# A change to a kernel

A Trainium2 kernel in Tile. Each change is traced through the code before it is run; then its result is given, and at the end why.

## The inputs

From the reference program:

~~~python
D_MODEL = 1024
BATCH = 1
SEQ = 1024
DEPTH = 2
CHUNK = 64
POOL_WINDOWS = (2, 4, 8, 16)
POOL_GROUPS = len(POOL_WINDOWS)
D_POOL = D_MODEL // 2
POOL_GW = D_POOL // POOL_GROUPS
D_CONV = D_MODEL // 2
CONV_WIDTH = 31
D_IN_EVEN = D_POOL + 2 * D_CONV
D_MIX_EVEN = D_POOL + D_CONV
SGU_LEN = 2 * CHUNK
SGU_HEADS = 4
D_SGU = D_MODEL
SGU_HD = D_SGU // SGU_HEADS
D_FF = 2816
FFN_CONV_WIDTH = 3
N_EVEN = (DEPTH + 1) // 2
N_ODD = DEPTH // 2
EPS = 1e-6
kernel_name = "pool_conformer_sgu_convffn_hybrid"
_first_inputs = setup_inputs
~~~

The reference program's inputs, by name, type and shape:

~~~text
x: float32 [1, 1024, 1024]
ev_w_in: float32 [1, 1024, 1536]
ev_pool_w: float32 [1, 4, 128, 128]
ev_pool_scale: float32 [1, 512]
ev_conv_w: float32 [1, 31, 512]
ev_conv_b: float32 [1, 512]
ev_cn_g: float32 [1, 512]
ev_cn_b: float32 [1, 512]
ev_w_out: float32 [1, 1024, 1024]
od_w_in: float32 [1, 1024, 2048]
od_vn_g: float32 [1, 1024]
od_vn_b: float32 [1, 1024]
od_w_s: float32 [1, 4, 128, 128]
od_b_s: float32 [1, 4, 128]
od_w_out: float32 [1, 1024, 1024]
ffn_w_up: float32 [2, 1024, 5632]
ffn_conv_w: float32 [2, 3, 5632]
ffn_conv_b: float32 [2, 5632]
ffn_w_down: float32 [2, 2816, 1024]
mix_norm_g: float32 [2, 1024]
ffn_norm_g: float32 [2, 1024]
final_norm_g: float32 [1024]
~~~

## The kernel

This version passes the check below. Parts that the changes do not touch are left out, as marked.

~~~python
from contextlib import ExitStack, contextmanager, nullcontext
import numpy as np
import concourse.bass as bass
import concourse.tile as tile
from concourse import mybir
from concourse._compat import with_exitstack
from concourse.masks import make_identity
F32 = mybir.dt.float32
F32R = mybir.dt.float32r
BF16 = mybir.dt.bfloat16
AF = mybir.ActivationFunctionType
ALU = mybir.AluOpType
PSUM = bass.MemoryType.PSUM
P = 128
D = 1024
S = 1024
HS = S // 2
KT = D // P
DP = 512
WINDOWS = (2, 4, 8, 16)
CW = 31
DFF = 2816
NF = DFF // P
NB = 2
PAD = 32
NSIDE = (9, 6, 8, 12)
LEAD = 6
LN0 = (36, 10, 4)
# ... lines 29 to 35 stand in the diff
for _name, _w in (
    ("mix_g", 2 * KT),
    ("ffn_g", 2 * KT),
    ("fin_g", KT),
    ("pool_scale", 4),
    ("conv_w", 4 * CW),
    ("conv_b", 4),
    ("cn_g", 4),
    ("cn_b", 4),
    ("vn_g", KT),
    ("vn_b", KT),
    ("fconv_w", 2 * 3 * 2 * NF),
    ("fconv_b", 2 * 2 * NF),
):
    COLS[_name] = _n
    _n += _w
NCOLS = _n
@with_exitstack
def trunk_kernel(ctx: ExitStack, tc: tile.TileContext, a: dict, out: bass.AP):
    nc = tc.nc
    xT, cols_d = a["xT"], a["cols"]
    const = ctx.enter_context(tc.tile_pool(name="const", bufs=1))
    xpool = ctx.enter_context(tc.tile_pool(name="xpool", bufs=1))
    actp = ctx.enter_context(tc.tile_pool(name="actp", bufs=28))
    npool = ctx.enter_context(tc.tile_pool(name="npool", bufs=2))
    tiny = ctx.enter_context(tc.tile_pool(name="tiny", bufs=2))
    now = {}
    @contextmanager
    def stage(name, psum):
        with (
            tc.tile_pool(name=name, bufs=1, reuse_waits="tile") as mp,
            tc.tile_pool(name=f"ps_{name}", bufs=psum, space=PSUM, reuse_waits="tile") as pp,
        ):
            now.update(mp=mp, pp=pp)
            yield mp
    def ps(name):
        return now["pp"].tile([P, HS], F32, tag="pp", name=name)
    def ps2(name):
        return [ps(f"{name}_{h}") for h in range(2)]
    def width(h):
        return HS if h < 2 else HS // 2
    def half(h):
        lo = h * HS if h < 2 else HS + (h - 2) * HS // 2
        return slice(lo, lo + width(h))
    pend = []
    def later(n, fn):
        pend.append([n, fn])
    def tick(n=1):
        for p in pend:
            p[0] -= n
        while True:
            due = [p for p in pend if p[0] <= 0]
            if not due:
                return
            pend.remove(due[0])
            due[0][1]()
    zero = const.tile([P, HS], BF16, name="zero")
    nc.vector.memset(zero, 0.0)
# ... lines 94 to 105 left out
    nc.scalar.activation(table, ones, AF.Sigmoid)
# ... lines 107 to 109 left out
    def col(name, i):
        c = COLS[name] + i
        return cols[:, c : c + 1]
    def split(src, H, L, leng=None):
        made = nc.scalar.copy(H, src)
        (leng or nc.gpsimd).tensor_tensor(L, src, H.bitcast(F32), op=ALU.subtract)
        return made
    def load_split(src_ap, shape, name, leng=None):
        mp = now["mp"]
        raw = mp.tile(shape, F32, tag="wr", name=f"r_{name}", bufs=2)
        nc.sync.dma_start(raw, src_ap)
        H = mp.tile(shape, F32R, tag="wh", name=f"H_{name}", bufs=4)
        L = mp.tile(shape, F32R, tag="wh", name=f"L_{name}", bufs=4)
        split(raw, H, L, leng)
        return H, L
    def wtile(w_d, name, leng=None):
        return load_split(w_d, [P, KT, P], name, leng=leng)
    def mm3(outs, wH, wL, xs, first, last):
        for o, (xH, xL) in zip(outs, xs):
            nc.tensor.matmul(o, wH, xH, start=first, stop=False)
            nc.tensor.matmul(o, wH, xL, start=False, stop=False)
        for o, (xH, xL) in zip(outs, xs):
            nc.tensor.matmul(o, wL, xH, start=False, stop=last)
        tick(sum(o.shape[-1] for o in outs) / HS)
    def gemm_half(o, W, act, h, ks=range(KT)):
        for k in ks:
            mm3([o], W[0][:, k], W[1][:, k], [act[k][h]], k == 0, k == KT - 1)
    def gemm(W, act, name):
        pt = ps2(f"p_{name}")
        for k in range(KT):
            mm3(pt, W[0][:, k], W[1][:, k], act[k], k == 0, k == KT - 1)
        return pt
    def gemm_pair(Ws, act, name):
        pts = [[None, None] for _ in range(2)]
        for h in range(2):
            for i in range(2):
                pts[i][h] = ps(f"p_{name}{i}_{h}")
                gemm_half(pts[i][h], Ws[i], act, h)
        return pts
    def token_sums(st, srcs):
        for tb in range(srcs[0].shape[-1] // P):
            for i, s in enumerate(srcs):
# ... lines 152 to 158 left out
    def rstd(st, n, scale, name):
        v = tiny.tile([P, n], F32, tag="v", name=f"v_{name}")
        nc.vector.tensor_scalar(v, st[:, :n], scale, EPS, op0=ALU.mult, op1=ALU.add)
        r = tiny.tile([P, n], F32, tag="r", name=f"r_{name}")
        nc.gpsimd.tensor_tensor(r, v, mhalf[:, :n], op=ALU.pow)
        return r
    def bcast(r, name):
        st = ps(f"bc_{name}")
        n = r.shape[-1]
# ... lines 168 to 176 left out
    x = [xpool.tile([P, S], F32, name=f"x{k}") for k in range(KT)]
    class Norm:
        def __init__(self, gname, goff, name, pool=npool, tags=("acc", "sq")):
            self.g, self.off, self.name, self.pool, self.tags = gname, goff, name, pool, tags
            self.acc = [{} for _ in range(4)]
        def feed(self, k, h, eng=nc.vector):
            n = f"{self.name}{k}{h}"
            acc = self.acc[h]
            sq = self.pool.tile([P, width(h)], F32, tag=self.tags[eng in acc], name=f"sq_{n}", bufs=2)
            nc.scalar.activation(sq, x[k][:, half(h)], AF.Square)
            if eng in acc:
                eng.tensor_tensor(acc[eng], acc[eng], sq, op=ALU.add)
            else:
                acc[eng] = sq
        def apply(self, h, fn, d0, d1):
            n = f"{self.name}{h}"
            def stats():
                st = ps(f"st_{n}")
                token_sums(st, list(self.acc[h].values()))
                r = rstd(st, width(h) // P, 1.0 / D, n)
                later(d1, lambda: fn(h, bcast(r, n)))
            later(d0, stats)
        def to(self, act):
            def fn(h, rb):
                for k in range(KT):
                    hf = npool.tile([P, HS], F32, tag="hf", name=f"hf_{self.name}{k}{h}", bufs=3)
                    nc.vector.scalar_tensor_tensor(
                        hf, x[k][:, half(h)], col(self.g, self.off + k), rb, op0=ALU.mult, op1=ALU.mult
                    )
                    H, L = act_half(act, k, h)
                    split(hf, H, L, nc.vector if k % 2 == 0 else nc.gpsimd)
            return fn
    def new_act(n):
        return [[None, None] for _ in range(n)]
    def act_half(act, k, h):
        t = actp.tile([P, 2, HS], F32R, tag="act", name=f"act{k}{h}")
        act[k][h] = [t[:, i] for i in range(2)]
        return act[k][h]
    def out_proj(w_d, act, nxt, fin, name, order=range(KT)):
        for h in range(2):
            for m in range(KT):
                W = wtile(w_d[m], f"{name}{m}_{h}")
                o = ps(f"po_{name}{h}{m}")
                for i, k in enumerate(order):
                    mm3([o], W[0][:, k], W[1][:, k], [act[k][h]], i == 0, i == KT - 1)
# ... lines 222 to 251 stand in the diff
                nc.gpsimd.tensor_tensor(s2, s1, a11, op=ALU.subtract)
            if p == 7:
                s3, s4 = self.sums
# ... lines 255 to 371 stand in the diff
                raws = []
                for part in range(2):
                    r = buf("raw", [P, KT, P], F32, f"r_u{layer}_{part}_{j}")
                    nc.sync.dma_start(r, a["w_up"][layer, part * NF + j])
                    raws.append(r)
# ... lines 377 to 508 stand in the diff
        for c in range(4):
            nc.gpsimd.memset(gl[c][:, :PAD], 0.0)
        y = [[None, None] for _ in range(4)]
        def conv(c, h, acc):
            def src(k):
                o = PAD + h * HS - (CW - 1 - k)
                return gl[c][:, o : o + HS]
            def w(k):
                return col("conv_w", c * CW + k)
            n = f"{c}{h}"
            nc.scalar.activation(acc, src(CW - 1), AF.Identity, bias=col("conv_b", c), scale=w(CW - 1))
            side = None
            for k in range(NSIDE[c]):
                pr = mp.tile([P, HS], F32, tag="pr" if k else "side", name=f"pr{n}_{k}", bufs=2)
                nc.scalar.activation(pr, src(k), AF.Copy, scale=w(k))
                if side is None:
                    side = pr
                else:
                    nc.gpsimd.tensor_tensor(side, side, pr, op=ALU.add)
            for k in range(CW - 2, NSIDE[c] - 1, -1):
                yield nc.vector.scalar_tensor_tensor(acc, src(k), w(k), acc, op0=ALU.mult, op1=ALU.add)
            if h == 0:
                y[c][0] = mp.tile([P, HS], F32, tag="y", name=f"y{c}0", bufs=4)
            else:
                y[c][1] = gl[c][:, PAD + HS :]
            nc.vector.tensor_tensor(y[c][h], acc, side, op=ALU.add)
        def convs(a_, b_, lead=0):
            runs = [conv(*i, ps("pc%d%d" % i)) for i in (a_, b_)]
            for step in range(lead):
                ins = next(runs[0])
            with tc.issue_after(ins.ins) if lead else nullcontext():
                while runs:
                    runs = [r for r in runs if next(r, None) is not None]
        n0 = [Norm("mix_g", 0, "n0"), Norm("mix_g", 0, "n0", mp, ("side", "pr"))]
        h0 = new_act(KT)
        rb = [mp.tile([P, HS], F32, tag="y", name=f"rb{h}", bufs=4) for h in range(2)]
        warm = ps("warm")
        for i in range(WARM):
            nc.tensor.matmul(warm[:, :P], ident, ident, start=True, stop=True)
        first = []
        for h in range(2):
            src = a["ev_in"][4 + 4 * h]
            raw = mp.tile([P, KT, P], F32, tag="wr", name=f"r_first{h}", bufs=2)
            W = [mp.tile([P, KT, P], F32R, tag="wh", name=f"{i}_first{h}", bufs=4) for i in "HL"]
            first.append(W)
            step = 4 if h else 2
            for lo in range(0, KT, step):
                ks = slice(lo, lo + step)
                nc.sync.dma_start(raw[:, ks], src[:, ks])
                last_split = split(raw[:, ks], W[0][:, ks], W[1][:, ks], nc.vector)
                if not h:
                    for k in range(lo, lo + step):
                        nc.sync.dma_start(x[k][:, half(0)], xT[k * P : (k + 1) * P, half(0)])
            if h:
                for k in range(KT):
                    nc.sync.dma_start(x[k][:, half(1)], xT[k * P : (k + 1) * P, half(1)])
        nc.scalar.dma_start(cols, cols_d)
        nc.sync.dma_start(pw, a["pool_w"].rearrange("g c d -> c g d"))
        for h in range(2):
            for k in range(KT):
                xk, g = x[k][:, half(h)], g0[:, k : k + 1]
                H, L = act_half(h0, k, h)
                made = nc.scalar.activation(H, xk, AF.Copy, scale=g)
                nc.vector.scalar_tensor_tensor(L, xk, g, H.bitcast(F32), op0=ALU.mult, op1=ALU.subtract)
        p0 = []
        def have_rb(h, p):
            nc.scalar.copy(rb[h], p)
            if h == 1:
                glu(0, *p0)
        for h in range(2):
            with tc.issue_after((made if h else last_split).ins):
                for k in range(KT):
                    n0[h].feed(k, h, nc.gpsimd if k % 2 and not h else nc.vector)
            n0[h].apply(h, have_rb, N0LAG[h], 3)
        def w_in(f):
            return wtile(a["ev_in"][f], f"win{f}")
        def glu(c, pv, pg):
            for h in range(2):
                g = gl[c][:, PAD + h * HS : PAD + (h + 1) * HS]
                nc.vector.tensor_tensor(g, pg[h], rb[h], op=ALU.mult)
                nc.scalar.activation(g, g, AF.Sigmoid)
                (nc.gpsimd if c else nc.vector).tensor_tensor(g, g, rb[h], op=ALU.mult)
                nc.vector.tensor_tensor(g, pv[h], g, op=ALU.mult)
# ... lines 592 to 595 left out
        def pool_group(g, delay):
            w = WINDOWS[g]
            n = HS + 16
            pz = gemm(w_in(g), h0, f"za{g}")
            pa = actp.tile([P, S], F32, tag="act", name=f"pa{g}")
            for h in range(2):
                u = npool.tile([P, n], F32, tag="hf", name=f"u{g}{h}", bufs=3)
                if h == 0:
                    nc.gpsimd.memset(u[:, :16], 0.0)
                else:
                    nc.vector.tensor_tensor(u[:, :16], pz[0][:, HS - 16 :], rb[0][:, HS - 16 :], op=ALU.mult)
                nc.vector.tensor_tensor(u[:, 16:], pz[h], rb[h], op=ALU.mult)
                s, width = u, 1
                while width < w:
                    t = npool.tile([P, n], F32, tag="acc", name=f"s{g}{h}_{width}")
                    lo = 16 - w + 2 * width
                    nc.gpsimd.tensor_tensor(t[:, lo:], s[:, lo:], s[:, lo - width : n - width], op=ALU.add)
                    s, width = t, 2 * width
                lo = 16
# ... lines 615 to 619 left out
            def mix():
# ... lines 621 to 623 left out
                H, L = [actp.tile([P, S], F32R, tag="act", name=f"ya{i}{g}") for i in "HL"]
# ... lines 625 to 631 left out
        def ln(h, d):
            acc = None
            def center():
# ... lines 635 to 638 left out
                for c in range(4):
# ... lines 640 to 643 left out
                    else:
                        sq = npool.tile([P, HS], F32, tag="sq", name=f"lsq{c}{h}", bufs=2)
# ... lines 646 to 653 left out
            def swish(r):
                rb = bcast(r, f"ln{h}")
                for c in range(4):
# ... lines 657 to 659 left out
                    sg = npool.tile([P, HS], F32, tag="hf", name=f"ysg{c}{h}", bufs=3)
                    nc.scalar.activation(sg, yt, AF.Sigmoid, bias=b)
                    nc.vector.scalar_tensor_tensor(yt, yt, b, sg, op0=ALU.add, op1=ALU.mult)
                    H, L = act_half(yb, c, h)
# ... lines 664 to 668 left out
        def wout(m, ks, name):
            src = a["ev_out"][m : m + 2, :, ks].rearrange("m p k c -> p m k c")
            return load_split(src, [P, 2, 4, P], name)
        def out_ya():
            for m in range(KT):
                if m % 2 == 0:
                    W = wout(m, slice(0, 4), f"evoa{m}")
# ... lines 676 to 680 left out
        def out_yb(h):
            for m in range(KT):
                if m % 2 == 0:
                    W = wout(m, slice(4, 8), f"evob{m}{h}")
# ... lines 685 to 711 left out
    with stage("mix1", 8) as mp:
        bias = mp.tile([P, KT, P], F32, name="bias")
        ws = mp.tile([P, 4, P], F32, name="ws")
        def spatial_weights():
            bs = mp.tile([P, 4, P], F32, tag="wr", name="bs", bufs=2)
# ... lines 717 to 722 left out
            pt = ps("rows")
# ... lines 724 to 726 left out
            for j in range(KT):
                q = slice(j // 2 * P, (j // 2 + 1) * P)
                nc.vector.scalar_tensor_tensor(
                    bias[:, j], pt[:, q], col("vn_b", j), bs[:, j // 2], op0=ALU.mult, op1=ALU.add
                )
        u = []
        def evict_u(j, pt):
            ut = actp.tile([P, S], F32, tag="act", name=f"ut{j}")
            for h in range(2):
                nc.scalar.activation(ut[:, half(h)], pt[h], AF.Gelu)
            u.append(ut)
        Ws = [wtile(a["od_u"][j], f"odu{j}") for j in range(2)]
        for j, pt in enumerate(gemm_pair(Ws, h2, "odu")):
            evict_u(j, pt)
        later(8, spatial_weights)
        for j in range(2, KT):
            evict_u(j, gemm(wtile(a["od_u"][j], f"odu{j}"), h2, f"odu{j}"))
        v = [[None, None] for _ in range(2)]
        def gate_in(h):
            for ch in range(2):
                pts = [ps(f"pv{h}{ch}_{i}") for i in range(4)]
                for k2 in range(4):
                    src = a["od_in"][k2 * 2 * P : (k2 + 1) * 2 * P, D + ch * HS : D + (ch + 1) * HS]
                    H, L = load_split(src.rearrange("(k p) c -> p k c", p=P), [P, 2, HS], f"wv{h}{ch}{k2}")
                    for kk in range(2):
                        k = 2 * k2 + kk
                        aH, aL = h2[k][h]
                        for n in range(4):
                            o = pts[n]
                            tn = slice(n * P, (n + 1) * P)
                            nc.tensor.matmul(o, aH[:, tn], H[:, kk], start=k == 0, stop=False)
                            nc.tensor.matmul(o, aH[:, tn], L[:, kk], start=False, stop=False)
                            nc.tensor.matmul(o, aL[:, tn], H[:, kk], start=False, stop=k == KT - 1)
                            tick()
                vt = mp.tile([P, 4, HS], F32, tag="v", name=f"v{h}{ch}", bufs=3)
# ... lines 762 to 764 left out
            st = tiny.tile([P, 4, 2, 6], F32, tag="bst", name=f"bst{h}", bufs=1)
            mv = tiny.tile([P, 4, 2], F32, tag="bmv", name=f"bmv{h}", bufs=1)
# ... lines 767 to 770 left out
            ve = tiny.tile([P, 4], F32, tag="v", name=f"ve{h}")
            nc.vector.tensor_scalar(ve, mv[:, :, 1], 1.0, EPS, op0=ALU.mult, op1=ALU.add)
            vr = tiny.tile([P, 4], F32, tag="r", name=f"vr{h}")
            nc.gpsimd.tensor_tensor(vr, ve, mhalf, op=ALU.pow)
            for ch in range(2):
                for n in range(4):
                    vt = v[h][ch][:, n]
                    nc.vector.tensor_scalar(
                        vt, vt, mv[:, n, 0:1], vr[:, n : n + 1], op0=ALU.subtract, op1=ALU.mult
                    )
        uv = new_act(KT)
        def spatial(h, j):
            pt = ps(f"psv{h}{j}")
# ... lines 784 to 787 left out
            nc.vector.scalar_tensor_tensor(
                sv, sv, col("vn_g", j), bias[:, j : j + 1].broadcast_to([P, 4, P]), op0=ALU.mult, op1=ALU.add
            )
            ut = u[j][:, half(h)]
            nc.vector.tensor_tensor(ut, pt, ut, op=ALU.mult)
            H, L = act_half(uv, j, h)
            split(ut, H, L, nc.vector if j % 2 == 0 else nc.gpsimd)
        gate_in(0)
        for j in range(KT):
            later(28 + 4 * j, lambda j=j: spatial(0, j))
        gate_in(1)
        tick(1000)
        for j in range(KT):
            later(28 + 4 * j, lambda j=j: spatial(1, j))
        n3 = Norm("ffn_g", KT, "n3")
        h3 = new_sets()
        out_proj(a["od_out"], uv, n3, first_sets(n3, h3), "odo")
    n4 = Norm("fin_g", 0, "n4")
    def final(h, rb):
        def store(k):
            xk = x[k][:, half(h)]
            nc.vector.scalar_tensor_tensor(xk, xk, col("fin_g", k), rb, op0=ALU.mult, op1=ALU.mult)
            nc.sync.dma_start(out[k * P : (k + 1) * P, half(h)], xk)
# ... lines 811 to 821 stand in the diff
    import concourse.bacc as bacc
    from concourse.bass_utils import run_bass_kernel_spmd
    i = {k: np.asarray(v) for k, v in inputs.items()}
    conv_w = i["ev_conv_w"][0].reshape(CW, 4, P).transpose(1, 0, 2)
    cols = [
        i["mix_norm_g"],
        i["ffn_norm_g"],
        i["final_norm_g"],
        i["ev_pool_scale"],
        conv_w,
        i["ev_conv_b"],
        i["ev_cn_g"],
        i["ev_cn_b"],
        i["od_vn_g"],
        i["od_vn_b"],
        i["ffn_conv_w"],
        i["ffn_conv_b"],
    ]
    arrays = {
        "xT": np.ascontiguousarray(i["x"][0].T),
        "cols": np.ascontiguousarray(np.concatenate([_columns(c) for c in cols], axis=1)),
        "ev_in": _tiles(i["ev_w_in"][0]),
        "pool_w": i["ev_pool_w"][0],
        "ev_out": _tiles(i["ev_w_out"][0]),
        "od_in": i["od_w_in"][0],
        "od_u": _tiles(i["od_w_in"][0][:, :D]),
        "wsT": np.ascontiguousarray(i["od_w_s"][0].transpose(2, 0, 1)),
# ... lines 849 to 855 stand in the diff
    aps = {
        k: nc.dram_tensor(f"in_{k}", v.shape, mybir.dt.from_np(v.dtype), kind="ExternalInput").ap()
        for k, v in arrays.items()
    }
    out = nc.dram_tensor("outT", (D, S), F32, kind="ExternalOutput").ap()
    with tile.TileContext(nc, schedule_with_timeline_sim=True) as tc:
        with tc.manual_schedule(engines={mybir.EngineType.PE}):
            trunk_kernel(tc, aps, out)
    r = run_bass_kernel_spmd(nc, [{f"in_{k}": v for k, v in arrays.items()}], core_ids=[0])
    return np.ascontiguousarray(r.results[0]["outT"].T)[None]
~~~

## The check

Each version is built for the chip and then run in the instruction-level simulator with its race detector on. The run must end, and the outputs must be finite and agree with the reference within bounds. A version can fail by a data race, a semaphore race, a deadlock, NaN or inf, wrong values, a read of memory that it has not written, or a refusal by the build. The simulator fills memory that was never written with NaN and refuses most reads of bytes that still belong to an earlier tile. Tile gives a tile its slot at its first write; tiles of one tag take their slots in the order in which the code first writes them, while other ready work may be reordered; a deadlock over slots is found when the kernel is built. The race detector takes semaphore waits and drains, with what follows from them, as order. Queue order serves between TensorE's matmuls and transposes, except in the row-tile case below; on another engine it does not order a compute instruction's write after an earlier compute instruction's read, whatever the distance. It also counts as data races, when nothing orders them, two engines on one PSUM bank and 32-partition quadrant, reads included; two matmuls from different row tiles of one tiling mode into one bank and quadrant; and two Pool instructions in which different Q7 cores both read or both write the same 16 partitions, the cores being counted from each operand's start partition. A wait on an engine's compute instruction covers its earlier compute instructions. Most reads of SBUF or PSUM bytes last written under another tensor's name are refused, padding included.

## Change 1, to the kernel above

~~~diff
--- before.py
+++ after.py
@@ -29,7 +29,7 @@
 LN1 = (8, 10, 5)
 WARM = 9
 N0LAG = (20, 33)
-NORM_LAG = ((8, 10), (6, 3), (7, 2), (0, 0))
+NORM_LAG = ((8, 10), (6, 5))
 EPS = 1e-6
 COLS = {}
 _n = 0
@@ -222,30 +222,41 @@
                 nc.vector.tensor_tensor(x[m][:, half(h)], o, x[m][:, half(h)], op=ALU.add)
                 nxt.feed(m, h)
             nxt.apply(h, fin, *NORM_LAG[h])
-    def new_set():
-        return actp.tile([P, 2, HS], F32R, tag="act", name="set")
     def put_set(sets, p, src, leng):
-        t = new_set()
+        t = actp.tile([P, 2, HS], F32R, tag="act", name="set")
         nc.scalar.copy(t[:, 0], src)
         leng.tensor_tensor(t[:, 1], src, t[:, 0].bitcast(F32), op=ALU.subtract)
         sets[p].append((t[:, 0], t[:, 1]))
-    BUFS = {"raw": 4, "S": 2, "hl": 6, "z": 3}
+    def new_sets():
+        return {p: [] for p in range(1, 8)}
+    UP_BUFS = {"raw": 4, "hl": 8, "z": 3}
+    DOWN_BUFS = {"raw": 10, "S": 4, "hl": 7}
     def buf(tag, shape, dtype, name):
-        if tag == "m":
-            return npool.tile(shape, dtype, tag="hf", name=name, bufs=3)
-        return now["mp"].tile(shape, dtype, tag=tag, name=name, bufs=BUFS[tag])
+        return now["mp"].tile(shape, dtype, tag=tag, name=name, bufs=now["bufs"][tag])
+    def hf_tile(name):
+        return npool.tile([P, HS], F32, tag="hf", name=name, bufs=3)
+    def matmul3(o, H, L, xH, xL, first, last):
+        nc.tensor.matmul(o, H, xH, start=first, stop=False, skip_group_check=True)
+        nc.tensor.matmul(o, H, xL, start=False, stop=False, skip_group_check=True)
+        nc.tensor.matmul(o, L, xH, start=False, stop=last, skip_group_check=True)
     class Quad:
-        def __init__(self, name, load, nk, sets, evict):
-            self.name, self.nk, self.sets, self.evict = name, nk, sets, evict
+        def __init__(self, name, load, sets, evict):
+            self.name, self.sets, self.evict = name, sets, evict
             self.load, self.a, self.sums = load, None, None
-        def operand(self, p):
+        def blocks(self):
             if self.a is None:
                 self.a = self.load()
-            a11, a12, a21, a22 = self.a
-            n = self.name
-            w = [P, self.nk, P]
+            return self.a
+        def parts(self, src, name):
+            t = buf("hl", [P, 2, 4 * P], F32R, f"w{name}_{self.name}")
+            H, L = [t[:, i].rearrange("p (k c) -> p k c", c=P) for i in range(2)]
+            nc.scalar.copy(H, src)
+            nc.gpsimd.tensor_tensor(L, src, H.bitcast(F32), op=ALU.subtract)
+            return H, L
+        def operand(self, p):
+            a11, a12, a21, a22 = self.blocks()
             if p == 5:
-                s = buf("S", [P, 2, self.nk * P], F32, f"S_{n}")
+                s = buf("hl", [P, 2, 4 * P], F32, f"S_{self.name}")
                 self.sums = [s[:, i].rearrange("p (k c) -> p k c", c=P) for i in range(2)]
                 s1, s2 = self.sums
                 nc.gpsimd.tensor_tensor(s1, a21, a22, op=ALU.add)
@@ -255,117 +266,118 @@
                 nc.gpsimd.tensor_tensor(s3, a11, a21, op=ALU.subtract)
                 nc.gpsimd.tensor_tensor(s4, a12, s4, op=ALU.subtract)
             src = {1: a11, 2: a12, 4: a22}[p] if p in (1, 2, 4) else self.sums[{5: 0, 6: 1, 7: 0, 3: 1}[p]]
-            t = buf("hl", [P, 2, self.nk * P], F32R, f"w{p}_{n}")
-            H, L = [t[:, i].rearrange("p (k c) -> p k c", c=P) for i in range(2)]
-            nc.scalar.copy(H, src)
-            nc.gpsimd.tensor_tensor(L, src, H.bitcast(F32), op=ALU.subtract)
-            return H, L
-        def product(self, p, o, start):
-            H, L = self.operand(p)
-            B = self.sets[p]
-            for k in range(self.nk):
-                xH, xL = B[k]
-                first = start and k == 0
-                nc.tensor.matmul(o, H[:, k], xH, start=first, stop=False, skip_group_check=True)
-                nc.tensor.matmul(o, H[:, k], xL, start=False, stop=False, skip_group_check=True)
-                nc.tensor.matmul(o, L[:, k], xH, start=False, stop=k == self.nk - 1, skip_group_check=True)
+            return self.parts(src, p)
+        def product(self, W, B, o, start):
+            for k in range(4):
+                matmul3(o, W[0][:, k], W[1][:, k], *B[k], start and k == 0, k == 3)
                 tick()
+        def bank(self, tag):
+            return now["pq"].tile([P, HS], F32, tag=tag, name=f"{tag}_{self.name}")
+        def copy_on(self, tag, src):
+            o = self.bank(tag)
+            if (tag, now["primed"].get(tag, 0)) in (("qb", 0), ("qb", 1), ("qe", 0), ("qe", 1)):
+                now["primed"][tag] = now["primed"].get(tag, 0) + 1
+                nc.tensor.matmul(o, zero[:, :P], zero, start=True, stop=True)
+            nc.scalar.copy(o, src)
+            return o
         def step(self, p):
-            n = self.name
+            W, B = self.operand(p), self.sets[p]
             if p == 1:
-                self.qa = now["pq"].tile([P, HS], F32, tag="qa", name=f"qa_{n}")
-                self.product(1, self.qa, True)
-                self.qb = now["pq"].tile([P, HS], F32, tag="qb", name=f"qb_{n}")
-                if now["primed"] < 2:
-                    now["primed"] += 1
-                    nc.tensor.matmul(self.qb, zero[:, :P], zero, start=True, stop=True)
-                nc.scalar.copy(self.qb, self.qa)
+                self.qa = self.bank("qa")
+                self.product(W, B, self.qa, True)
+                self.qb = self.copy_on("qb", self.qa)
             elif p == 5:
-                self.qe = now["pq"].tile([P, HS], F32, tag="qe", name=f"qe_{n}")
-                self.product(5, self.qe, True)
-                self.s5 = buf("m", [P, HS], F32, f"s5_{n}")
+                self.qe = self.bank("qe")
+                self.product(W, B, self.qe, True)
+                self.s5 = hf_tile(f"s5_{self.name}")
                 nc.scalar.copy(self.s5, self.qe)
-                self.evict(5, self)
             elif p == 6:
-                self.product(6, self.qb, False)
+                self.product(W, B, self.qb, False)
                 nc.vector.tensor_tensor(self.qe, self.qb, self.s5, op=ALU.add)
             elif p == 2:
-                self.product(2, self.qa, False)
-                self.evict(11, self)
+                self.product(W, B, self.qa, False)
+                self.evict(0, 0, self.qa)
             elif p == 7:
-                self.product(7, self.qb, False)
-                self.evict(22, self)
+                self.product(W, B, self.qb, False)
+                c22 = ps(f"c22_{self.name}")
+                nc.vector.tensor_tensor(c22, self.qb, self.s5, op=ALU.add)
+                self.evict(1, 1, c22)
             elif p == 3:
-                self.product(3, self.qe, False)
-                self.evict(12, self)
+                self.product(W, B, self.qe, False)
+                self.evict(0, 1, self.qe)
             else:
-                self.product(4, self.qb, False)
-                self.evict(21, self)
-    def run_quads(quads, half_first):
+                self.product(W, B, self.qb, False)
+                self.evict(1, 0, self.qb)
+        def early(self):
+            W = self.W = [None, None, None, None]
+            a = self.blocks()
+            o = [None, None]
+            self.on = [None, None]
+            for part in range(2):
+                W[2 * part] = self.parts(a[2 * part], f"e{2 * part}")
+                o[part] = self.bank("qa")
+                self.product(W[2 * part], self.sets[1], o[part], True)
+                self.on[part] = self.copy_on(("qb", "qe")[part], o[part])
+            for part in range(2):
+                W[2 * part + 1] = self.parts(a[2 * part + 1], f"e{2 * part + 1}")
+                self.product(W[2 * part + 1], self.sets[2], o[part], False)
+                self.evict(part, 0, o[part])
+        def late(self):
+            for part in range(2):
+                for i, p in enumerate((5, 3)):
+                    self.product(self.W[2 * part + i], self.sets[p], self.on[part], False)
+                self.evict(part, 1, self.on[part])
+    def run_quads(quads, n_early):
+        for q in quads[:n_early]:
+            q.early()
+        for q in quads[:n_early]:
+            q.late()
         n = len(quads)
-        order, i0 = [(0, 1), (0, 5)], 0
-        if half_first:
-            order = [(0, 1), (0, 2), (1, 1), (1, 2), (0, 5), (1, 5), (0, 6), (1, 6), (0, 7), (1, 7)]
-            order += [(0, 3), (1, 3), (0, 4), (2, 1), (1, 4), (2, 5)]
-            i0 = 2
-        for i in range(i0, n):
+        order = [(n_early, 1), (n_early, 5)]
+        for i in range(n_early, n):
             order += [(i, 6), (i, 2), (i + 1, 1), (i, 7), (i, 3), (i + 1, 5), (i, 4)]
         for i, p in order:
             if i < n:
-                yield i, p
                 quads[i].step(p)
     def first_sets(nxt, sets):
+        b0, b1 = [], []
+        n = nxt.name
+        def minus(eng, o, one, two):
+            eng.tensor_tensor(o, one, two, op=ALU.subtract)
+        def others(k):
+            last = k == 3
+            b12, b22 = b1[k][:, 0], b1[k][:, 1]
+            t1, b21 = b0[k][:, 0], b0[k][:, 1]
+            minus(nc.vector, t1, b22, t1)
+            put_set(sets, 6, t1, nc.vector)
+            t4 = hf_tile(f"t4_{n}") if last else b21
+            minus(nc.gpsimd, t4, b21, t1)
+            put_set(sets, 4, t4, nc.gpsimd)
+            t3 = hf_tile(f"t3_{n}") if last else b12
+            minus(nc.gpsimd, t3, b22, b12)
+            put_set(sets, 7, t3, nc.vector)
         def fn(h, rb):
             def norm(k, o):
                 nc.vector.scalar_tensor_tensor(
                     o, x[k][:, half(h)], col(nxt.g, nxt.off + k), rb, op0=ALU.mult, op1=ALU.mult
                 )
-            n = f"{nxt.name}"
-            if h == 0:
-                for p, lo in ((1, 0), (2, 4)):
-                    for k in range(lo, lo + 4):
-                        hf = npool.tile([P, HS], F32, tag="hf", name=f"hf_{n}{k}", bufs=3)
-                        norm(k, hf)
-                        put_set(sets, p, hf, nc.vector if k % 2 == 0 else nc.gpsimd)
-                return
             for k in range(4):
-                b, t, t34 = [buf("z", [P, 2, HS], F32, f"{i}_{n}{k}") for i in ("b", "t", "t34")]
-                norm(k, b[:, 0])
-                H, L = [i.bitcast(F32) for i in sets[1][k]]
-                nc.vector.tensor_tensor(t[:, 0], b[:, 0], H, op=ALU.subtract)
-                nc.vector.tensor_tensor(t[:, 0], t[:, 0], L, op=ALU.subtract)
-                put_set(sets, 5, t[:, 0], nc.gpsimd)
-                norm(k + 4, b[:, 1])
-                nc.vector.tensor_tensor(t[:, 1], b[:, 1], t[:, 0], op=ALU.subtract)
-                put_set(sets, 6, t[:, 1], nc.vector)
-                nc.vector.tensor_tensor(t34[:, 0], b[:, 1], b[:, 0], op=ALU.subtract)
-                put_set(sets, 7, t34[:, 0], nc.vector if k % 2 else nc.gpsimd)
-                put_set(sets, 3, b[:, 1], nc.gpsimd)
-                H, L = [i.bitcast(F32) for i in sets[2][k]]
-                nc.vector.tensor_tensor(t34[:, 1], H, t[:, 1], op=ALU.subtract)
-                nc.vector.tensor_tensor(t34[:, 1], t34[:, 1], L, op=ALU.add)
-                put_set(sets, 4, t34[:, 1], nc.vector)
+                b = actp.tile([P, 2, HS], F32, tag="act", name=f"b{h}_{n}{k}")
+                (b1 if h else b0).append(b)
+                for i in range(2):
+                    norm(k + 4 * i, b[:, i])
+                if h == 0:
+                    for i in range(2):
+                        put_set(sets, 1 + i, b[:, i], (nc.vector, nc.gpsimd)[i])
+                else:
+                    put_set(sets, 3, b[:, 1], nc.gpsimd)
+                    t1 = b0[k][:, 0]
+                    minus(nc.vector, t1, b[:, 0], t1)
+                    put_set(sets, 5, t1, nc.vector)
+                    later(14 + 6 * k, lambda k=k: others(k))
         return fn
-    def new_sets():
-        return {p: [] for p in range(1, 8)}
     NP = NF // 2
-    def turns(cap=3, window=4, build=9.0, mm=4.8):
-        done, made, free, t, last, todo = [0] * 4, [], [0.0] * NP, 0.0, 0.0, []
-        while min(done) < NP:
-            m = len([x for x in todo if x[0] == "turn"]) % 4
-            while len(made) < NP and len(made) < min(done) + window:
-                i = len(made)
-                last = max(last, free[i - window] if i >= window else 0.0) + build
-                made.append(last)
-                todo.append(("build", i))
-            lo = done[m]
-            hi = min(max(sum(a <= t for a in made), lo + 1), lo + cap, len(made))
-            t = max(t, made[hi - 1]) + mm * (hi - lo)
-            todo.append(("turn", m, lo, hi))
-            done[m] = hi
-            for i in range(min(done)):
-                free[i] = free[i] or t
-        return todo
+    EARLY = 2
     def up(layer, sets, hid_d):
         def load(j):
             def fn():
@@ -377,132 +389,168 @@
                 return raws[0][:, :4], raws[0][:, 4:], raws[1][:, :4], raws[1][:, 4:]
             return fn
         def evict(j):
-            z, edge = [None, None], [None]
-            def taps(part):
+            z, edge, done = [None, None], [None, None], []
+            def new_z(part):
+                if part == 1 and j == EARLY - 1:
+                    return [
+                        npool.tile([P, HS], F32, tag="sq", name=f"z{part}{h}_{layer}_{j}", bufs=2) for h in range(2)
+                    ]
+                t = buf("z", [P, 2, HS], F32, f"z{part}_{layer}_{j}")
+                return [t[:, h] for h in range(2)] + [t]
+            def fn(part, h, src):
                 f = part * NF + j
                 w = [col("fconv_w", (layer * 3 + i) * 2 * NF + f) for i in range(3)]
-                return w, col("fconv_b", layer * 2 * NF + f)
-            def main(part, h, src):
-                w, b = taps(part)
+                b = col("fconv_b", layer * 2 * NF + f)
                 if z[part] is None:
-                    z[part] = buf("z", [P, 2, HS], F32, f"z{part}_{layer}_{j}")
-                o = z[part][:, h]
+                    z[part] = new_z(part)
+                o = z[part][h]
                 nc.scalar.activation(o, src, AF.Identity, bias=b, scale=w[2])
                 for s in (1, 2):
                     nc.vector.scalar_tensor_tensor(
                         o[:, s:], src[:, : HS - s], w[2 - s], o[:, s:], op0=ALU.mult, op1=ALU.add
                     )
-            def border(part, last):
-                w, _ = taps(part)
-                o = z[part][:, 1]
-                for s in (1, 2):
-                    nc.vector.scalar_tensor_tensor(
-                        o[:, :s], last[:, 2 - s :], w[2 - s], o[:, :s], op0=ALU.mult, op1=ALU.add
-                    )
-            def fn(c, q):
-                if c == 11:
-                    main(0, 0, q.qa)
-                    edge[0] = tiny.tile([P, 2], F32, tag="edge", name=f"edge{layer}_{j}", bufs=3)
-                    nc.scalar.copy(edge[0], q.qa[:, HS - 2 :])
-                elif c == 22:
-                    nc.vector.tensor_tensor(q.s5, q.qb, q.s5, op=ALU.add)
-                    main(1, 1, q.s5)
-                elif c == 12:
-                    main(0, 1, q.qe)
-                    border(0, edge[0])
-                elif c == 21:
-                    main(1, 0, q.qb)
-                    border(1, q.qb[:, HS - 2 :])
+                done.append((part, h))
+                if h == 0:
+                    edge[part] = src[:, HS - 2 :]
+                    if (part, 1) not in done:
+                        e = tiny.tile([P, 2], F32, tag="edge", name=f"edge{part}{layer}_{j}", bufs=6)
+                        nc.scalar.copy(e, edge[part])
+                        edge[part] = e
+                if (part, 0) in done and (part, 1) in done:
+                    o, e = z[part][1], edge[part]
+                    for i, c, t in ((0, 1, 1), (0, 0, 0), (1, 1, 0)):
+                        oc = o[:, i : i + 1]
+                        nc.scalar.activation(oc, e[:, c : c + 1], AF.Identity, bias=oc, scale=w[t])
+                if len(done) == 4:
                     for h in range(2):
-                        sg = buf("m", [P, HS], F32, f"sg{layer}_{j}{h}")
-                        nc.scalar.activation(sg, z[1][:, h], AF.Sigmoid)
-                        nc.vector.tensor_tensor(z[1][:, h], z[1][:, h], sg, op=ALU.mult)
-                        nc.vector.tensor_tensor(z[0][:, h], z[0][:, h], z[1][:, h], op=ALU.mult)
-                    nc.sync.dma_start(hid_d[j], z[0])
+                        sg = ps(f"sg{layer}_{j}{h}")
+                        nc.scalar.activation(sg, z[1][h], AF.Sigmoid)
+                        nc.vector.tensor_tensor(sg, z[1][h], sg, op=ALU.mult)
+                        nc.vector.tensor_tensor(z[0][h], z[0][h], sg, op=ALU.mult)
+                    nc.sync.dma_start(hid_d[j], z[0][2])
             return fn
-        quads = [Quad(f"u{layer}_{j}", load(j), 4, sets, evict(j)) for j in range(NF)]
-        for _ in run_quads(quads, True):
-            pass
-    def down(layer, hid_d, nxt):
-        made = {}
-        def build(i):
-            z = []
-            for f in (2 * i, 2 * i + 1):
-                t = buf("z", [P, 2, HS], F32, f"d{layer}_{f}")
-                nc.sync.dma_start(t, hid_d[f])
-                z.append(t)
-            b11, b12, b21, b22 = z[0][:, 0], z[0][:, 1], z[1][:, 0], z[1][:, 1]
-            t12 = buf("z", [P, 2, HS], F32, f"t12d{layer}_{i}")
-            s = new_sets()
-            put_set(s, 1, b11, nc.vector)
-            nc.vector.tensor_tensor(t12[:, 0], b12, b11, op=ALU.subtract)
-            put_set(s, 5, t12[:, 0], nc.vector)
-            nc.vector.tensor_tensor(t12[:, 1], b22, t12[:, 0], op=ALU.subtract)
-            put_set(s, 6, t12[:, 1], nc.vector)
-            put_set(s, 2, b21, nc.vector)
-            nc.vector.tensor_tensor(b12, b22, b12, op=ALU.subtract)
-            put_set(s, 7, b12, nc.vector)
-            put_set(s, 3, b22, nc.vector)
-            nc.vector.tensor_tensor(b21, b21, t12[:, 1], op=ALU.subtract)
-            put_set(s, 4, b21, nc.vector)
-            made[i] = s
-        def load(m, lo, hi):
-            def fn():
-                raws = []
-                for mm in (2 * m, 2 * m + 1):
-                    r = buf("raw", [P, 2 * (hi - lo), P], F32, f"r_d{layer}_{mm}_{lo}")
-                    nc.sync.dma_start(r, a["w_down"][layer, mm, :, 2 * lo : 2 * hi])
-                    raws.append(r.rearrange("p (k two) c -> p two k c", two=2))
-                return raws[0][:, 0], raws[0][:, 1], raws[1][:, 0], raws[1][:, 1]
-            return fn
-        def evict(m, final):
-            def add(mm, h, src, eng=nc.vector):
-                xs = x[mm][:, half(h)]
-                eng.tensor_tensor(xs, src, xs, op=ALU.add)
-            def fn(c, q):
-                if c == 5:
-                    add(2 * m + 1, 1, q.s5, nc.gpsimd)
-                    return
-                mm, h, src = {
-                    11: (2 * m, 0, q.qa), 22: (2 * m + 1, 1, q.qb), 12: (2 * m, 1, q.qe), 21: (2 * m + 1, 0, q.qb)
-                }[c]
-                add(mm, h, src)
-                if final:
-                    nxt.feed(mm, h)
-            return fn
-        todo = turns()
-        quads = []
-        when = {}
-        for what in todo:
-            if what[0] == "build":
-                when.setdefault(len(quads), []).append(what[1])
+        run_quads([Quad(f"u{layer}_{j}", load(j), sets, evict(j)) for j in range(NF)], EARLY)
+    def down(layer, hid_d, nxt, fin):
+        A, B = [[None] * 4 for _ in range(2)]
+        hid, s2, s3 = {}, {}, {}
+        s3_d = [tc.dram_tile([P, HS], F32, name=f"s3_{layer}_{i}") for i in range(NP)]
+        def hidden(i):
+            if i not in hid:
+                b = []
+                for f in (2 * i, 2 * i + 1):
+                    t = actp.tile([P, 2, HS], F32, tag="act", name=f"hid{layer}_{f}")
+                    nc.sync.dma_start(t, hid_d[f])
+                    b += [t[:, 1], t[:, 0]]
+                hid[i] = b
+            return hid[i]
+        def raw(r, c, i):
+            t = buf("raw", [P, HS], F32, f"d{r}{c}_{layer}_{i}")
+            nc.sync.dma_start(t, a["w_down"][layer, r, c, i])
+            return t
+        def tt(eng, o, one, two, op=ALU.subtract):
+            eng.tensor_tensor(o, one, two, op=op)
+        def weights(p, i):
+            if p in (1, 2, 4):
+                src = raw(*{1: (0, 0), 2: (0, 1), 4: (1, 1)}[p], i)
+            elif p == 7:
+                src = buf("raw", [P, HS], F32, f"ds3_{layer}_{i}")
+                nc.sync.dma_start(src, s3_d[i])
             else:
-                _, m, lo, hi = what
-                class Sets:
-                    def __init__(self, lo, hi):
-                        self.lo, self.hi = lo, hi
-                    def __getitem__(self, p):
-                        return [made[i][p][0] for i in range(self.lo, self.hi)]
-                quads.append(
-                    Quad(f"d{layer}_{m}_{lo}", load(m, lo, hi), hi - lo, Sets(lo, hi), evict(m, hi == NP))
-                )
-        for i, p in run_quads(quads, False):
-            if p == 1:
-                for b in when.get(i, ()):
-                    build(b)
+                src = buf("S", [P, HS], F32, f"s{p}_{layer}_{i}")
+                if p == 5:
+                    tt(nc.gpsimd, src, raw(1, 0, i), raw(1, 1, i), ALU.add)
+                elif p == 6:
+                    a11, a21 = raw(0, 0, i), raw(1, 0, i)
+                    tt(nc.gpsimd, a11, a11, a21)
+                    nc.sync.dma_start(s3_d[i], a11)
+                    tt(nc.vector, src, raw(1, 1, i), a11)
+                    s2[i] = src
+                else:
+                    tt(nc.gpsimd, src, raw(0, 1, i), s2.pop(i))
+            t = buf("hl", [P, 2, HS], F32R, f"w{p}_{layer}_{i}")
+            nc.scalar.copy(t[:, 0], src)
+            tt(nc.gpsimd, t[:, 1], src, t[:, 0].bitcast(F32))
+            return t[:, 0], t[:, 1]
+        def operand(p, i):
+            b11, b12, b21, b22 = hidden(i)
+            if p == 5:
+                tt(nc.vector, b11, b12, b11)
+            elif p == 6:
+                tt(nc.vector, b11, b22, b11)
+            elif p == 7:
+                tt(nc.vector, b12, b22, b12)
+            elif p == 4:
+                tt(nc.vector, b21, b21, b11)
+            src = {1: b11, 5: b11, 6: b11, 3: b22, 7: b12, 2: b21, 4: b21}[p]
+            s = {p: []}
+            put_set(s, p, src, nc.vector)
+            return s[p][0]
+        def product(q, O, W, X, first, last):
+            c = slice(q * P, (q + 1) * P)
+            matmul3(O[q], W[0][:, c], W[1][:, c], *X, first, last)
+            tick()
+        def step(p, i):
+            O, first = {1: (A, True), 6: (A, False), 7: (A, False), 5: (B, True), 3: (B, False), 2: (B, True)}[p]
+            first = first and i == 0
+            W, X = weights(p, i), operand(p, i)
+            for q in range(4):
+                if first:
+                    O[q] = ps(f"p{p}_{layer}_{q}")
+                product(q, O, W, X, first, i == NP - 1)
+        def take(O, q, part, h, final=False):
+            m = 2 * q + part
+            xs = x[m][:, half(h)]
+            nc.vector.tensor_tensor(xs, O[q], xs, op=ALU.add)
+            if final:
+                nxt.feed(m, h)
+        def takes(O, part, h, final=False):
+            for q in range(4):
+                take(O, q, part, h, final)
+        def two(p, r, after_p, after_r):
+            for i in range(NP + 2):
+                if i < NP:
+                    step(p, i)
+                    if i == NP - 1:
+                        after_p()
+                if i >= 2:
+                    step(r, i - 2)
+            after_r()
+        def x12():
+            takes(A, 0, 0)
+        two(1, 5, lambda: takes(A, 0, 1), lambda: takes(B, 1, 0))
+        two(6, 3, x12, lambda: takes(B, 0, 0, True))
+        for i in range(NP):
+            step(7, i)
+        takes(A, 1, 0, True)
+        for i in range(NP):
+            step(2, i)
+        takes(B, 0, 1, True)
+        nxt.apply(0, fin, 5, 8)
+        tail = NP - 3
+        ops = []
+        for i in range(NP):
+            ops.append((weights(4, i), operand(4, i)))
+            if i < tail:
+                for q in range(4):
+                    product(q, A, *ops[i], False, False)
+        for q in range(4):
+            for i in range(tail, NP):
+                product(q, A, *ops[i], False, i == NP - 1)
+            take(A, q, 1, 1, True)
+        nxt.apply(1, fin, *NORM_LAG[1])
     def ffn(layer, sets, nxt, fin):
         hid_d = [tc.dram_tile([P, 2, HS], F32, name=f"hid{layer}_{j}") for j in range(NF)]
         with (
-            stage(f"ffn{layer}", 2) as fp,
             tc.tile_pool(name=f"pq{layer}", bufs=2, space=PSUM, reuse_waits="tile") as pq,
+            stage(f"up{layer}", 2),
         ):
-            now.update(pq=pq, primed=0)
-            tick(1000)
+            now.update(pq=pq, primed={}, bufs=UP_BUFS)
             up(layer, sets, hid_d)
-            down(layer, hid_d, nxt)
-            for h in range(2):
-                nxt.apply(h, fin, 0, 0)
-            tick(1000)
+        with stage(f"down{layer}", 8):
+            now.update(bufs=DOWN_BUFS)
+            down(layer, hid_d, nxt, fin)
+            while pend and layer == NB - 1:
+                tick()
     with stage("mix0", 8) as mp:
         pw = mp.tile([P, 4, P], F32, name="pw")
         gl = [mp.tile([P, PAD + S], F32, name=f"gl{c}") for c in range(4)]
@@ -811,11 +859,13 @@
         for k in range(KT):
             later(0, lambda k=k: store(k))
     ffn(1, h3, n4, final)
-    while pend:
-        tick(1)
 def _tiles(w):
     k, f = w.shape
     return np.ascontiguousarray(w.reshape(k // P, P, f // P, P).transpose(2, 1, 0, 3))
+def _blocks(w):
+    k, m = w.shape
+    t = w.reshape(k // P // 2, 2, P, m // P // 2, 2, P).transpose(4, 1, 0, 2, 3, 5)
+    return np.ascontiguousarray(t.reshape(2, 2, k // P // 2, P, m // 2))
 def _columns(v):
     return np.ascontiguousarray(v).reshape(-1, P).T
 def kernel(**inputs):
@@ -849,7 +899,7 @@
         "b_s": i["od_b_s"][0],
         "od_out": _tiles(i["od_w_out"][0]),
         "w_up": np.stack([_tiles(w) for w in i["ffn_w_up"]]),
-        "w_down": np.stack([_tiles(w) for w in i["ffn_w_down"]]),
+        "w_down": np.stack([_blocks(w) for w in i["ffn_w_down"]]),
     }
     arrays = {k: np.ascontiguousarray(v) for k, v in arrays.items()}
     nc = bacc.Bacc("TRN2", target_bir_lowering=False, num_devices=1, dynamic_dma_scratch_size=1024)
~~~

### Trace

1. Hunks in order.
- `NORM_LAG` shrinks to two entries, still indexed by h = 0, 1.
- `put_set` is inlined. `BUFS` splits into `UP_BUFS` and `DOWN_BUFS`. `Quad` gains `copy_on`, `early` and `late` (PSUM tags qa, qb, qe in `pq`); `c22` is a new "pp" tile.
- `first_sets` keeps b0 and b1 in "act" slots and defers sets 6, 4, 7 through `later(14 + 6 * k, others)`.
- `up.evict` gains a generic `fn(part, h, src)`, z tiles in "sq", `edge` with 6 bufs, `sg` in PSUM, and border taps on ScalarE.
- `down` is rewritten on eight "pp" banks A and B, with DRAM tiles `s3_d` and swapped token halves.
- `ffn` splits into two stages and drops both `tick(1000)`; the final drain moves inside.
- `_blocks` gives a new `w_down` layout.

2. Are the sets present when read in `up`? After `out_proj`, `nxt.apply(0, fin, 8, 10)` fires during the 64 ticks of h=1, so sets 1 and 2 exist.
- `apply(1, fin, 6, 5)` stays pending into `up`: stats run at tick 6 and fn at tick 11.
- `early` gives 4 products × 4 ticks per quad, 32 ticks for two quads, so sets 5 and 3 exist for `late`.
- `others(k)` fires at 11+14+6k = 25, 31, 37, 43. Set 6 is first used after 32+32+8 = 72 ticks.
- Stats and `bcast` call `ps`, which then points at the 2-bank pool of `up`; `pq` takes 3×2 banks, 8 in all.
- Layer 0's tail (lines 685 to 711) is left out.

3. Does "act" (28 slots) deadlock?
- Layer 1, h=0 fn: the 8 uv h=1 tiles are live, plus 4 b and 8 sets, 20 in all. The uv tiles free as `out_proj` ends.
- h=1 adds 4 b and 8 sets, giving 24.
- `others(0)`: set6 makes 25 and set4 26; b0[0] is then dead, 25; set7 makes 26; b1[0] is dead, 25. Each k nets +1.
- k=3 starts at 27 and set6 makes 28. `t4` goes to `hf_tile`, reading b21 and t1, which frees b0[3] (27). set4 makes 28. `t3` goes to hf, freeing b1[3] (27). set7 makes 28. The `last` branch closes the count exactly.

4. "hf" (3 slots) and "sq" (2 slots).
- t4 and t3 die at their `put_set`, before `s5` first appears in quad 2.
- s5(i) lives until step (i,7) and s5(i+1) is made after it; `sg` no longer uses hf.
- Quad 1's part-1 z takes both "sq" slots. The norm's `sq` tiles are dead by then, and `acc` sits under tag "acc".
- "z": quad 0 takes 2 and quad 1 takes 1, making 3. "hl": 4+4 = 8, freed in `late`. "edge": 4 of 6.
- "raw": quad 1's load can use slots 3 and 4.

5. Written-bits in `early` and `late`.
- qb and qe each get two tiles, each primed by a `start=True` zero matmul over all 512 columns, overwritten by `nc.scalar.copy`, then accumulated with `start=False`. The Trainium skill, PSUM — Partial Sum Buffer, states that ScalarE writes leave the bits as they are and a flagless matmul adds where they are set.
- With both qb tiles live together, both banks are primed, and later qb tiles inherit set bits. `self.qe` in step 5 sets its own bits with `start=True`.
- Values: o[part] = a·B11 + a'·B21, and on[part] = a·B11 + a·(B12−B11) + a'·B22 = a·B12 + a'·B22. Correct for both parts.

6. The Winograd algebra in `others`.
- t1 = b12−b11; t2 = b22−t1 (set 6); set 4 = b21−t2; set 7 = b22−b12.
- These equal the old expressions. In-place updates come after the `put_set` reads in program order, and Tile orders them.
- `step(7)`: c22 = qb + s5 has one PSUM input. `sg` ops: `tensor_tensor(sg, z, sg)` and `(z0, z0, sg)` each have one PSUM input, fp32.

7. Border taps.
- Old: out[0] += w1·last[1] + w0·last[0]; out[1] += w0·last[1].
- New triples: (0,1,1), (0,0,0), (1,1,0), the same sums.
- For part 1 in a Strassen quad, (1,1) is done before (1,0), so `edge` reads `qb[:, HS-2:]` directly, a single-column ScalarE read of PSUM. `bias=oc` with out `oc` is a [P,1] SBUF pointer.
- Tile's bank tracker serialises these reads against VectorE's reads of qb.
- "pp" (2 banks): c22 dies after its evict, and sg0 and sg1 follow.

8. `down` algebra. hidden gives b11 = hid[2i] half 1 and b12 = half 0, so column 1 is h=1.
- A = P1, taken into x[2q], h=1. B = P5, taken into x[2q+1], h=0.
- A += P6 with S2 = a22−(a11−a21) and T2 = b22−t1; `x12` adds U2 to x[2q], h=0.
- B restarts? Step 3 has `(B, False)`, so B = P5+P3 is added to x[2q], h=0. The total U2+P5+P3 = C12, final.
- A += P7 gives U3, added to x[2q+1], h=0, with P5 already added: C22.
- B = P2 completes C11. A += a22·(b21−T2) gives C21 in x[2q+1], h=1.
- In `two(6,3)`, `s2.pop(i-2)` finds its entry. At most three S2 tiles plus one S4 are live, 4 = "S" bufs.
- `_blocks` transposes to (m two, k two, pair, p, q, c), so r is the output parity and c the k parity, matching `raw(r, c, i)`.

9. Reopened groups. A and B continue with `start=False` after a `stop` and a VectorE read; `skip_group_check=True` is on every `matmul3`, and the bits stay set. TensorE writes after `take` are ordered by Tile.

10. PSUM slots in `down` (8).
- A and old B hold 8. New B in step 2 waits for `takes(B,0,0)`, which is issued earlier.
- After `takes(B,0,1)` four banks are free for `apply(0)`'s stats (tick 5) and bcast (tick 13).
- For layer 1 the drain loop finishes `apply(1)` inside the stage. For layer 0 it fires in mix1's first `gemm_pair`, at ticks 6 and 11, before the h=1 half starts at tick 16. `apply(0)` fired during step 4, so `h2[k][0]` exists.

11. "act" in `down`.
- 22 hid tiles plus operand sets rotate through 6 spare slots. `up`'s sets die as the last quad ends.
- hid[2i] dies after step (4,i) reads b11, having served step 7.
- At tick 13 of step 4, about i=3: 8 hid tiles are freed, and layer 0's fin adds 8 tiles: 14+8+1 = 23.
- Tail: operands 8 to 10 are held, with at most 6 hid, 3 operands and 8 h2.
- "hl": 3 held of 7. "raw": each tile dies after the reads in its own `weights` call.

12. `s3_d[i]` is written by DMA from a11 in step 6 and read in step 7 under the same name; Tile tracks DRAM tiles, as it does `hid_d`.

13. Space.
- `up`: raw 16 + hl 32 + z 12 = 60 KiB, equal to the old 16+8+24+12.
- `down`: 20+8+28 = 56 KiB. `edge` grows by 96 bytes per partition at most.
- The full total cannot be formed, since lines are left out.

14. Weighing. No fault was followed to failure. The riskiest accesses are the accumulation onto ScalarE-seeded qb and qe banks, closed by the priming matmul in `copy_on`, and the exact 28-slot count, closed by the `hf_tile` branch at `last`. The forecast is a pass, with a slot deadlock or space refusal at the stage boundaries as the residual risk.

Verdict before the run: it passes the check (chance of passing: 66 in 100).

### Result

The version passed the check. It also gave the right result on a Trainium2 chip.

## Why change 1 passed

A near version deadlocked:

~~~text
DeadlockException: Deadlock detected!
Tile w2_0_9_7439 (needed by I-7440, InstTensorCopy from kernel.py::471) is waiting for a slot of tag 'hl' of pool 'down0' (bufs=7); all of that tag's slots are held by w2_0_2_7245, w2_0_3_7274, w2_0_4_7294, w2_0_5_7359, w2_0_6_7379, w2_0_7_7399, w2_0_8_7419.
Tile st_n20_7257 (needed by I-7258, InstMatmult from kernel.py::152) is waiting for a slot of tag 'pp' of pool 'ps_down0' (bufs=8); all of that tag's slots are held by p1_0_0_5829, p1_0_1_5833, p1_0_2_5837, p1_0_3_5841, p2_0_0_7207, p2_0_1_7211, p2_0_2_7215, p2_0_3_7219.
[cut]
~~~

From that version to this one:

~~~diff
--- before.py
+++ after.py
@@ -523,8 +523,8 @@
             step(7, i)
         takes(A, 1, 0, True)
-        nxt.apply(0, fin, 10, 8)
         for i in range(NP):
             step(2, i)
         takes(B, 0, 1, True)
+        nxt.apply(0, fin, 5, 8)
         tail = NP - 3
         ops = []
~~~

The tightest place is the 8-slot "pp" tag in `down`: A and B hold four banks each, and the norm's `stats` needs a ninth tile, `ps(f"st_{n}")`. The line that keeps it right is `nxt.apply(0, fin, 5, 8)`, placed after `takes(B, 0, 1, True)`. B's four tiles are released by those takes, so stats (tick 5 of step 4) and `bcast` (tick 13) each find a free slot while A continues.

The near version issued `nxt.apply(0, fin, 10, 8)` before the step-2 loop. Each step gives 4 ticks, so tick 10 falls in the second product of step (2,2). The message matches: `st_n20_7257` waits for "pp", held by `p1_0_0` to `p1_0_3` (A) and `p2_0_0` to `p2_0_3` (B). A frees only after step 4, and B only at its takes after i = 10. The stats matmul stands ahead of the remaining step-2 matmuls in the `manual_schedule` PE order; the message agrees, since the first "hl" holder is `w2_0_2`, whose last two products follow tick 10. So `w2_0_2` to `w2_0_8` are never released and fill the 7 "hl" slots, and `w2_0_9` waits.

The rule comes from the message and the code: when all slots of a tag are held, a tile gets a slot only when a holder is released. That deadlock over slots yields no program. The passing version also gave the right result on the chip.

The trace in hindsight. Step 10 decided it: it counted A and B as eight banks and placed `apply(0)`'s stats and bcast after `takes(B,0,1)`, the order the near version lacks. Step 11's counts hold. Tick 13 is the first product of i=3, and `operand(4, i)` still uses `b21` in `hid[2i+1]` and `b11` in `hid[2i]`, so both tiles of a pair die there: 14 remain, 14+8+1 = 23 of 28, and the tail holds at most 6. Step 1 is false in "`put_set` is inlined": `new_set` is inlined into `put_set`, which remains. Steps 2 and 13 rested on left-out lines. The result settles the residual doubts on slot deadlock and space at the stage boundaries.

To carry over. When a deferred `later` callback that allocates from a full PSUM tag is placed among long-lived accumulators, count ticks to where it fires and check that a holder of that tag is released before that point in TensorE order.
